# Transformer block: differential attention, windowed pooling and a 32-expert mixture

A Trainium2 kernel in raw Bass, and a series of changes to it. Each change is traced through the code, then its result is given.

The kernel runs one block over 512 tokens as five concurrent engine programs that are ordered by hand-placed semaphores. After attention, pooling and routing, an expert loop of 16 trips with two experts each gathers token rows into `xg`, turns them on the PE, runs the gate-up matmuls from two alternating weight slots and the down matmuls from one, and scatters `y_rows` into `ys_dram`. SP loads weights, GpSimd issues the indirect gathers and scatters, ScalarE computes sigmoids and writes `y_rows`, and VectorE builds indices, clamps and evacuates PSUM. A second loop of up to 15 trips handles experts with more than 128 tokens. The counts `idx_ready`, `gathered`, `gu_done`, `yt_ready`, `y_turned`, `yr_ready` and `scattered` carry each block from engine to engine.

## The inputs

The reference program's inputs, by name, type and shape:

~~~text
x: float32 [1, 512, 1024]
positions: int32 [1, 512]
attn_norm_w: float32 [1, 1024]
w_in: float32 [1, 1024, 2048]
lambda_q1: float32 [1, 64]
lambda_k1: float32 [1, 64]
lambda_q2: float32 [1, 64]
lambda_k2: float32 [1, 64]
subln_w: float32 [1, 128]
pool_w: float32 [1, 4, 128, 128]
pool_scale: float32 [1, 512]
w_out: float32 [1, 1024, 1024]
ffn_norm_w: float32 [1, 1024]
router_w: float32 [1, 1024, 32]
router_b: float32 [1, 32]
w_gate_up: float32 [1, 32, 1024, 2048]
b_gate_up: float32 [1, 32, 2048]
w_down: float32 [1, 32, 1024, 1024]
b_down: float32 [1, 32, 1024]
final_norm_w: float32 [1024]
~~~

## The kernel

This version passes the check below. Parts that the changes do not touch are left out, as marked.

~~~python
import concourse.bass as bass
from concourse import mybir
from contextlib import ExitStack
import math
import numpy as np
F32 = mybir.dt.float32
BF16 = mybir.dt.bfloat16
I32 = mybir.dt.int32
U32 = mybir.dt.uint32
ALU = mybir.AluOpType
ACT = mybir.ActivationFunctionType
AX = mybir.AxisListType.X
P = 128
S = 512
D = 1024
TT = S // P
KT = D // P
HEADS = 4
QKD = 64
ROT = 16
WINDOWS = (2, 4, 8, 16)
POOL_ORDER = (3, 2, 1, 0)
NE = 32
TOPK = 4
F = D
FT = F // P
BLK = 128
MAX_EXTRA = 15
LAM_INIT = 0.8 - 0.6 * math.exp(0.0)
SCALE = QKD ** -0.5
EPS = 1e-5
ALPHA = 1.702
LIMIT = 7.0
THETA = 500000.0
NEG = -1.0e30
OUT_OF_TOKENS = 1024
OUT_OF_ROWS = 4096
# ... lines 38 to 41 left out
ROUND = 12582912.0
PI_SAFE = 3.1415925
LOOP_DVE = 2 * (3 + 2 + 2 * FT)
EXTRA_DVE = 1 + 2 + 3 + 2 * FT
class Count:
    def __init__(self, eng, sem):
        self.eng, self.sem, self.n, self.off = eng, sem, 0, None
    def tick(self, ins):
        ins.then_inc(self.sem, 1)
        self.n += 1
        return self
    def settle(self):
        if self.off is None:
            self.eng.wait_ge(self.sem, self.n)
        else:
            self.eng.wait_ge(self.sem, self.off + self.n)
def hybrid_block(nc, x, positions, attn_norm_w, w_in, lambda_q1, lambda_k1, lambda_q2, lambda_k2,
# ... lines 59 to 61 left out
    with ctx:
        def sb(name, shape, dt=F32):
            return ctx.enter_context(nc.sbuf_tensor(name, shape, dt))
        def sem(name):
            return ctx.enter_context(nc.semaphore(name))
# ... lines 67 to 83 left out
        slot_b = gu_slot[1][:, :, :].rearrange("p a b -> p (a b)")
        def part(flat, at, *dims):
            n = int(np.prod(dims))
            v = flat[:, at:at + n]
            if len(dims) == 1:
                return v
            names = "abcd"[:len(dims)]
            return v.rearrange("p (%s) -> p %s" % (" ".join(names), " ".join(names)),
                               **dict(zip(names, dims)))
        h_t = part(slot_a, 0, KT, S)
# ... lines 94 to 113 left out
        h2_t = part(sh, 9216, KT, P)
        xg = part(sh, 0, D)
        xe_t = part(sh, 1024, 2, KT, BLK)
        one_hot = part(sh, 3072, TT, BLK)
# ... lines 118 to 126 left out
        y_t = part(sh, 8192, KT, BLK)
        y_rows = part(sh, 9216, D)
        top8 = part(sh, 5888, TT, 8)
        top_idx = part(sh, 5920, TT, 8).bitcast(U32)
# ... lines 131 to 145 left out
        ov_cmp2 = part(sh, 7424, MAX_EXTRA, NE)
        sm = small[:, :]
        ss_x = sm[:, 0:4]
        rstd_x = sm[:, 4:8]
        neg_lam = sm[:, 8:9]
        mx = part(sm, 9, 2, 2)
        nbias = part(sm, 13, 2, 2)
        esum = part(sm, 17, 2, 2)
        rsum = part(sm, 21, 2, 2)
        coef = part(sm, 25, 2, 1)
        ss_o = part(sm, 27, TT, HEADS)
        rstd_o = part(sm, 43, TT, HEADS)
        half_neg = sm[:, 59:75]
        bias_now = part(sm, 75, 2, 24)
        gate_col = part(sm, 123, 2, 1)
        idx_src = sm[:, 125:127].bitcast(U32)
        idx_dst = sm[:, 127:129].bitcast(U32)
        next_gate = sm[:, 162:163]
        next_dst = sm[:, 163:164]
        spot_now = sm[:, 156:160]
        junk_f = sm[:, 160:161]
        row_id = sm[:, 161:162]
        edge = sm[:, 164:180]
        extra_e = counts_i[0:1, NE + 2:NE + 2 + MAX_EXTRA]
        ss_2 = sm[:, 130:134]
        rstd_2 = sm[:, 134:138]
        extra_base = sm[:, 138:138 + MAX_EXTRA]
        rows = part(sh, 7168, P)[0:36, :]
        rows_i = part(sh, 7296, P)[0:36, :].bitcast(I32)
        AN, FN, PS, SL, POS = 0, 8, 16, 20, 32
# ... lines 176 to 188 left out
        ps = ctx.enter_context(nc.psum_tensor("ps", [P, 8, 512], F32))
        def bank4(b):
            return ps[:, b, :].rearrange("p (a c) -> p a c", a=4)
        x2_dram = nc.dram_tensor("x2_dram", [S, D], F32).ap()
        xn_dram = nc.dram_tensor("xn_dram", [S, D], F32).ap()
        ys_dram = nc.dram_tensor("ys_dram", [TOPK * S, D], F32).ap()
# ... lines 195 to 275 left out
        idx_sum = sem("indices_summed")
        idx_ready = sem("indices_ready")
        gathered = sem("rows_gathered")
        x_turned = sem("expert_rows_turned")
        xe_ready = sem("expert_x_t_ready")
        gu_done = sem("gu_pair_done")
        g_ready = sem("gate_clamped")
        gu_evac = sem("gu_pair_evacuated")
        sig_ready = sem("sigmoid_ready")
        act_ready = sem("act_tile_ready")
        dn_used = sem("dn_chunk_used")
        yt_ready = sem("y_t_ready")
        y_turned = sem("y_turned")
        yr_ready = sem("y_rows_ready")
        scattered = sem("y_rows_scattered")
        all_scattered = sem("all_scattered")
        pool_touched = sem("pool_touched")
        ex_loaded = sem("extra_weights_loaded")
        ys_loaded = [sem(f"ys_loaded{i}") for i in range(TT)]
        fnw_loaded = sem("final_norm_w_loaded")
        moe_sum = sem("moe_summed")
        sumsq3 = sem("sumsq_final")
        rstd3_done = sem("rstd_final_done")
        out_ready = sem("out_tile_ready")
        out_stored = sem("out_stored")
        ys_sb = part(slot_a, 0, TT, TOPK, D)
        x2_sb = part(slot_b, 0, TT, D)
        fnw_sb = part(slot_b, 4096, D)
        sq3 = part(slot_b, 5120, D)
        block = ctx.enter_context(nc.Block())
        @block.sync
        def _(sp):
# ... lines 308 to 312 left out
            sp.dma_start(w_out_sb[:, :, :], w_out_v).then_inc(s_wout, 16)
            def load_gu(slot, e, signal):
                for c in range(4):
                    src = w_gu_v[e] if isinstance(e, int) else \
                        w_gu_v[bass.ds(e, 1)].rearrange("a p j c -> (a p) j c")
                    sp.dma_start(gu_slot[slot][:, 2 * c:2 * c + 2, :],
                                 src[:, 2 * c:2 * c + 2, :]).then_inc(signal, 16)
            def load_dn_chunk(c, e, signal):
                src = w_dn_v[e] if isinstance(e, int) else \
                    w_dn_v[bass.ds(e, 1)].rearrange("a p j c -> (a p) j c")
                sp.dma_start(dn_slot[:, 2 * c:2 * c + 2, :], src[:, 2 * c:2 * c + 2, :]).then_inc(signal, 16)
            sp.wait_ge(u_proj, 4)
            load_gu(1, 0, gu_loaded[1])
# ... lines 326 to 328 left out
            load_gu(0, 1, gu_loaded[0])
            with sp.Fori(0, NE // 2 - 1) as it:
                for s in range(2):
                    for c in range(4):
                        sp.wait_ge(dn_used, it * 8 + (4 * s + c + 1))
                        load_dn_chunk(c, it * 2 + s, dn_loaded[c])
                    sp.wait_ge(gu_done, it * 16 + (8 * s + 8))
                    load_gu(1 - s, it * 2 + (s + 2), gu_loaded[1 - s])
            for e in range(NE - 2, NE):
                for c in range(4):
                    sp.wait_ge(dn_used, 4 * e + c + 1)
                    load_dn_chunk(c, e, dn_loaded[c])
            sp.wait_ge(extra_ready, 1)
            n_extra = sp.value_load(counts_i[0:1, NE:NE + 1], min_val=0, max_val=MAX_EXTRA)
            with sp.Fori(0, MAX_EXTRA) as i:
                with sp.If(n_extra > i):
                    e = sp.value_load(extra_e[0:1, bass.ds(i, 1)], min_val=0, max_val=NE - 1)
                    sp.wait_ge(gu_done, i * FT + FT * NE)
                    load_gu(0, e, ex_loaded)
                    sp.wait_ge(dn_used, i * 4 + 4 * (NE + 1))
                    for c in range(4):
                        load_dn_chunk(c, e, ex_loaded)
            sp.wait_ge(all_scattered, 1)
            for i in range(TT):
                sp.dma_start(x2_sb[:, i, :], x2_tiles[i]).then_inc(ys_loaded[i], 16)
# ... lines 354 to 358 left out
            sp.wait_ge(out_stored, 16 * TT)
        @block.gpsimd
        def _(pool):
            seq = Count(pool, pool_seq)
            seq.tick(nc.gpsimd.memset(ident[:, :], 0.0))
            seq.tick(nc.gpsimd.memset(ident_h[:, :], 0.0))
            seq.tick(nc.gpsimd.memset(causal[:, :], 0.0))
            seq.tick(nc.gpsimd.memset(before[:, :], 1.0))
            nc.gpsimd.memset(ones_h[:, :], 1.0).then_inc(consts, 1)
            nc.gpsimd.memset(half_neg, -0.5).then_inc(consts, 1)
            nc.gpsimd.memset(ones_f, 1.0).then_inc(consts, 1)
            seq.settle()
            for t in (ident, ident_h):
                nc.gpsimd.affine_select(out=t[:, :], in_=t[:, :], compare_op=ALU.not_equal, fill=1.0,
                                        base=0, pattern=[[-1, P]], channel_multiplier=1).then_inc(consts, 1)
            nc.gpsimd.affine_select(out=causal[:, :], in_=causal[:, :], compare_op=ALU.is_ge, fill=NEG,
                                    base=0, pattern=[[-1, P]], channel_multiplier=1).then_inc(consts, 1)
            nc.gpsimd.affine_select(out=before[:, :], in_=before[:, :], compare_op=ALU.is_ge, fill=0.0,
                                    base=-1, pattern=[[1, P]], channel_multiplier=-1).then_inc(consts, 1)
            nc.gpsimd.iota(row_id, pattern=[[0, 1]], base=0, channel_multiplier=1,
                           allow_small_or_imprecise_dtypes=True).then_inc(consts, 1)
            nc.gpsimd.iota(iota_n[:, :], pattern=[[1, BLK]], base=0, channel_multiplier=0,
                           allow_small_or_imprecise_dtypes=True).then_inc(consts, 1)
            def rstd(sums, result, exponent, width, signal):
                seq.tick(nc.gpsimd.tensor_scalar(result, sums, 1.0 / width, EPS, ALU.mult, ALU.add))
                seq.settle()
                nc.gpsimd.tensor_tensor(result, result, exponent, ALU.pow).then_inc(signal, 1)
            pool.wait_ge(consts, 9)
            for i in range(TT):
                pool.wait_ge(sumsq, i + 1)
                rstd(ss_x[:, i:i + 1], rstd_x[:, i:i + 1], half_neg[:, 0:1], D, rstd_done)
            def o_rstds(i):
                pool.wait_ge(o_copied, 4 * i + 4)
                rstd(ss_o[:, i, :], rstd_o[:, i, :], half_neg[:, 0:4], P, o_rstd)
            pool.wait_ge(turned, 2)
            pool.wait_ge(lam_bc, 1)
            pool.dma_start(pool_w_sb, pool_w[0].rearrange("g c d -> c g d")).then_inc(s_poolw, 16)
            pool.wait_ge(rows_ready, 3)
            for n, g in enumerate(POOL_ORDER):
                w = WINDOWS[g]
                pool.wait_ge(u_ready, n + 1)
                bufs = [pool_tmp, pool_d[:, g, :]]
                src, step = u_t[:, g, :], 1
                while step < w:
                    dst = bufs[0]
                    seq.tick(nc.gpsimd.tensor_copy(dst[:, 0:step], src[:, 0:step]))
                    seq.tick(nc.gpsimd.tensor_tensor(dst[:, step:S], src[:, step:S], src[:, 0:S - step], ALU.add))
                    seq.settle()
                    src, step, bufs = dst, 2 * step, bufs[::-1]
                seq.tick(nc.gpsimd.tensor_tensor(src[:, 0:w], src[:, 0:w], edge[:, 0:w], ALU.mult))
                seq.tick(nc.gpsimd.tensor_scalar(src[:, w:S], src[:, w:S], 1.0 / w, 0.0, ALU.mult, ALU.add))
                seq.settle()
                nc.gpsimd.tensor_tensor(pool_d[:, g, :], src, u_t[:, g, :], ALU.subtract).then_inc(pooled, 1)
                pool.wait_ge(pooled, n + 1)
            for i in range(TT):
                o_rstds(i)
            for i in range(TT):
                pool.wait_ge(sumsq2, i + 1)
                rstd(ss_2[:, i:i + 1], rstd_2[:, i:i + 1], half_neg[:, 0:1], D, rstd2_done)
            pool.wait_ge(x2_stored, 16 * TT)
            pool.wait_ge(xn2_ready, TT)
            nc.gpsimd.memset(xg, 0.0).then_inc(tables, 1)
            pool.wait_ge(tables, 1)
            def touch(at, signal=pool_touched):
                return nc.gpsimd.tensor_tensor(sm[:, 180 + at:181 + at], half_neg[:, 0:1], half_neg[:, 0:1],
                                               ALU.add).then_inc(signal, 1)
            def gather(b, n_idx):
                pool.wait_ge(idx_ready, n_idx)
                touch(2)
                pool.indirect_dma_start(
                    out=xg, out_offset=None, in_=xn_dram,
                    in_offset=bass.IndirectOffsetOnAxis(ap=idx_src[:, b:b + 1], axis=0),
                    bounds_check=S - 1, oob_is_err=False).then_inc(gathered, 16)
            def scatter(b, n_rows):
                pool.wait_ge(yr_ready, n_rows)
                touch(b)
                pool.indirect_dma_start(
                    out=ys_dram, out_offset=bass.IndirectOffsetOnAxis(ap=idx_dst[:, b:b + 1], axis=0),
                    in_=y_rows, in_offset=None,
                    bounds_check=TOPK * S - 1, oob_is_err=False).then_inc(scattered, 16)
            pool.wait_ge(xn_stored, 16 * TT)
            gather(0, 1)
            with pool.Fori(0, NE // 2) as it:
                for s in range(2):
                    scatter(1 - s, it * 2 + (s + 1))
                    gather(1 - s, it * 2 + (s + 2))
            scatter(1, NE + 1)
            pool.wait_ge(extra_ready, 1)
            n_extra = pool.value_load(counts_i[0:1, NE:NE + 1], min_val=0, max_val=MAX_EXTRA)
            with pool.Fori(0, MAX_EXTRA) as i:
                with pool.If(n_extra > i):
                    gather(0, i + (NE + 2))
                    scatter(0, i + (NE + 2))
            pool.wait_ge(scattered, n_extra * 16 + 16 * (NE + 1))
            touch(3, all_scattered)
            for i in range(TT):
                pool.wait_ge(sumsq3, i + 1)
                rstd(ss_x[:, i:i + 1], rstd_x[:, i:i + 1], half_neg[:, 0:1], D, rstd3_done)
        @block.scalar
        def _(act):
            seq = Count(act, act_seq)
            for at, w, n in ((AN, attn_norm_w, 8), (FN, ffn_norm_w, 8), (PS, pool_scale, 4), (SL, subln_w, 1)):
                act.wait_ge(rows_ready, 1)
                act.dma_start(rows[at:at + n, :], w[0].rearrange("(a b) -> a b", b=P)).then_inc(s_small, 16)
            act.dma_start(rows_i[POS:POS + 4, :], positions[0].rearrange("(a b) -> a b", b=P)).then_inc(s_small, 16)
            act.dma_start(bias_rows[:, 0:2 * F], b_gate_up[0]).then_inc(s_bias, 16)
            act.dma_start(bias_rows[:, 2 * F:3 * F], b_down[0]).then_inc(s_bias, 16)
            for a, (q, k) in enumerate(((lambda_q1, lambda_k1), (lambda_q2, lambda_k2))):
                act.dma_start(lam_in[:, a, 0, :], q).then_inc(s_lam_in, 16)
# ... lines 468 to 480 left out
            def copy_qkt(n):
                s, i = divmod(n, TT)
                act.wait_ge(qk_turned, n + 1)
                nc.scalar.activation(qk_t[:, s, :, P * i:P * i + P], bank4(4 + n % 2), ACT.Copy).then_inc(qkt_ready, 1)
# ... lines 485 to 494 left out
            def take_o(n):
                i, h = divmod(n, HEADS)
                act.wait_ge(pv_done, n + 1)
                if n == 0:
                    act.wait_ge(roped, 8)
                seq.tick(nc.scalar.activation(o_sb[:, i, h, :], ps[:, 6, P * h:P * h + P], ACT.Copy))
                nc.scalar.activation(square_out[:, P * h:P * h + P], ps[:, 6, P * h:P * h + P], ACT.Square,
                                     accum_out=ss_o[:, i, h:h + 1]).then_inc(o_copied, 1)
# ... lines 503 to 541 left out
                nc.scalar.activation(gate4[:, i, :], top8[:, i, 0:TOPK], ACT.Exp, bias=neg_top[:, i:i + 1],
                                     accum_out=gate_sum[:, i:i + 1]).then_inc(gate_exp, 1)
            def sigmoid(b, n):
                act.wait_ge(g_ready, n)
                nc.scalar.activation(s_t[:, b, :], g_t[:, b, :], ACT.Sigmoid, scale=ALPHA).then_inc(sig_ready, 1)
            def take_rows(b, n):
                act.wait_ge(y_turned, n)
                nc.scalar.activation(y_rows, ps[:, 6:8, :].rearrange("p a b -> p (a b)"), ACT.Copy,
                                     scale=gate_col[:, b, 0:1]).then_inc(yr_ready, 1)
            with act.Fori(0, NE // 2) as it:
                for s in range(2):
                    for m in range(FT):
                        sigmoid(m % 2, it * 16 + (8 * s + m + 1))
                        if m == 1:
                            act.wait_ge(scattered, (it * 2 + s) * 16)
                            take_rows(1 - s, it * 2 + (s + 1))
            act.wait_ge(scattered, 16 * NE)
            take_rows(1, NE + 1)
            act.wait_ge(extra_ready, 1)
            n_extra = act.value_load(counts_i[0:1, NE:NE + 1], min_val=0, max_val=MAX_EXTRA)
            with act.Fori(0, MAX_EXTRA) as i:
                with act.If(n_extra > i):
                    for m in range(FT):
                        sigmoid(m % 2, i * 8 + (8 * NE + m + 1))
                    act.wait_ge(scattered, i * 16 + 16 * (NE + 1))
                    take_rows(0, i + (NE + 2))
            act.wait_ge(all_scattered, 1)
            act.dma_start(fnw_sb, final_norm_w.rearrange("(a n) -> a n", a=1).to_broadcast([P, D])).then_inc(fnw_loaded, 16)
            for i in range(TT):
                act.wait_ge(moe_sum, i + 1)
                if i:
                    act.wait_ge(sumsq3, i)
                nc.scalar.activation(sq3, x2_sb[:, i, :], ACT.Square,
                                     accum_out=ss_x[:, i:i + 1]).then_inc(sumsq3, 1)
        @block.vector
        def _(dve):
            V = nc.vector
            seq = Count(dve, dve_seq)
            V.memset(rows, 0.0).then_inc(rows_ready, 1)
# ... lines 581 to 590 left out
            def norm_x(i):
                dve.wait_ge(rstd_done, i + 1)
                if i >= 2:
                    dve.wait_ge(xn_turned, i - 1)
                V.tensor_scalar(xn1_sb[:, i % 2, :], x_sb[:, i, :], rstd_x[:, i:i + 1], None, ALU.mult).then_inc(xn_ready, 1)
# ... lines 596 to 643 left out
            for n in range(8):
# ... lines 645 to 652 left out
                seq.tick(V.tensor_tensor(rb[:, :, 0:8], src[:, :, 8:16], si[:, :, 0:8], ALU.mult))
                seq.tick(V.tensor_tensor(rb[:, :, 8:16], src[:, :, 0:8], si[:, :, 8:16], ALU.mult))
                seq.settle()
                V.tensor_tensor(dst[:, :, 0:16], ra, rb, ALU.add).then_inc(roped, 1)
            def evac_mix(n):
                w = P * (n // HEADS + 1)
                dve.wait_ge(mix_turned, n + 1)
                V.tensor_copy(mix_t[:, n % 2, 0:w], ps[:, 4 + n % 2, 0:w]).then_inc(mixt_ready, 1)
            for n in range(16):
                b, w = n % 2, P * (n // HEADS + 1)
                dve.wait_ge(scored, n + 1)
                seq.tick(V.reduce_max(mx[:, b, :], ps[:, 2 * b:2 * b + 2, 0:w], AX))
                seq.settle()
                V.tensor_scalar(nbias[:, b, :], mx[:, b, :], -SCALE, None, ALU.mult).then_inc(maxed, 1)
                if n >= 2:
                    evac_mix(n - 2)
                dve.wait_ge(exped, 2 * n + 2)
                seq.tick(V.reciprocal(rsum[:, b, :], esum[:, b, :]))
                seq.settle()
                V.tensor_tensor(coef[:, b, :], rsum[:, b, 1:2], neg_lam, ALU.mult).then_inc(coefed, 1)
                dve.wait_ge(scaled, n + 1)
                V.scalar_tensor_tensor(mix[:, b, 0:w], probs[:, b, 0, 0:w], rsum[:, b, 0:1], probs[:, b, 1, 0:w],
                                       ALU.mult, ALU.add).then_inc(mixed, 1)
            evac_mix(14)
            evac_mix(15)
            def take_cat(i):
                dve.wait_ge(o_turned, i + 1)
                V.tensor_scalar(cat_t[:, 0:4, P * i:P * i + P], bank4(4 + i % 2), vec_t[:, SL:SL + 1],
                                1.0 - LAM_INIT, ALU.mult, ALU.mult).then_inc(cat_attn, 1)
            for i in range(TT):
                dve.wait_ge(o_rstd, i + 1)
                V.tensor_tensor(o_sb[:, i], o_sb[:, i], rstd_o[:, i, :, None].to_broadcast([P, HEADS, P]),
                                ALU.mult).then_inc(o_normed, 1)
                if i:
                    take_cat(i - 1)
            take_cat(TT - 1)
            for i in range(TT):
                dve.wait_ge(out_proj, i + 1)
# ... lines 691 to 747 left out
            seq.tick(V.tensor_scalar(spot, spot, -1.0, None, ALU.add))
            seq.tick(V.tensor_copy(counts_i[0:1, 0:NE], ps[0:1, 5, 0:NE]))
            seq.tick(V.tensor_copy(count_f, ps[:, 5, 0:NE]))
            seq.settle()
            def hot(e):
                src = spot[:, :, e:e + 1] if isinstance(e, int) else spot[:, :, bass.ds(e, 1)]
                V.tensor_tensor(one_hot, iota_n[:, None, :].to_broadcast([P, TT, BLK]),
                                src.to_broadcast([P, TT, BLK]), ALU.is_equal).then_inc(hot_ready, 1)
            def take_indices(b, n):
                dve.wait_ge(idx_sum, n)
                seq.tick(V.tensor_copy(next_gate, ps[:, 4, 1:2]))
                seq.tick(V.tensor_scalar(next_dst, ps[:, 4, 2:3], float(OUT_OF_ROWS), None, ALU.add))
                V.tensor_scalar(idx_src[:, b:b + 1], ps[:, 4, 0:1], float(OUT_OF_TOKENS), None,
                                ALU.add).then_inc(idx_ready, 1)
            def start_block(b, e, n_before, n_touched):
                dve.wait_ge(scattered, n_before)
                dve.wait_ge(pool_touched, n_touched)
                seq.settle()
                seq.tick(V.tensor_copy(gate_col[:, b, :], next_gate))
                seq.tick(V.tensor_copy(idx_dst[:, b:b + 1], next_dst))
                src = bias_t[:, e, :] if isinstance(e, int) else \
                    bias_t[:, bass.ds(e, 1), :].rearrange("p a c -> p (a c)")
                seq.tick(V.tensor_copy(bias_now[:, b, :], src))
                seq.settle()
            def take_x(b, n):
                dve.wait_ge(x_turned, n)
                V.tensor_tensor(xe_t[:, b], ps[:, 4:6, :].rearrange("p a (c n) -> p (a c) n", c=4),
                                vec_t[:, FN:FN + 8, None].to_broadcast([P, KT, BLK]), ALU.mult).then_inc(xe_ready, 1)
            def take_y(b, n):
                dve.wait_ge(dn_used, n * 4)
                V.tensor_tensor(y_t, ps[:, 2:4, :].rearrange("p a (c n) -> p (a c) n", c=4),
                                bias_now[:, b, 16:24, None].to_broadcast([P, KT, BLK]), ALU.add).then_inc(yt_ready, 1)
            def clamp(b, s, m, n):
                dve.wait_ge(gu_done, n)
                V.tensor_scalar(g_t[:, b, :], ps[:, b, 0:BLK], bias_now[:, s, m:m + 1], LIMIT,
                                ALU.add, ALU.min).then_inc(g_ready, 1)
                V.tensor_scalar(u1_t[:, b, :], ps[:, b, BLK:2 * BLK], bias_now[:, s, FT + m:FT + m + 1], -LIMIT,
                                ALU.add, ALU.max).then_inc(gu_evac, 1)
            def finish_act(b, m, n):
                dve.wait_ge(gu_evac, n + 2)
                seq.tick(V.tensor_scalar(u2_t[:, b, :], u1_t[:, b, :], LIMIT, 1.0, ALU.min, ALU.add))
                dve.wait_ge(sig_ready, n)
                seq.tick(V.tensor_tensor(s_t[:, b, :], g_t[:, b, :], s_t[:, b, :], ALU.mult))
                seq.settle()
                V.tensor_tensor(act_t[:, m, :], u2_t[:, b, :], s_t[:, b, :], ALU.mult).then_inc(act_ready, 1)
            seq.tick(V.memset(bias_now[:, 1, :], 0.0))
            seq.tick(V.memset(gate_col[:, 1, :], 0.0))
            seq.tick(V.memset(junk_f, float(OUT_OF_ROWS)))
            seq.settle()
            seq.tick(V.tensor_copy(idx_dst[:, 1:2], junk_f))
            seq.settle()
            dve.wait_ge(x2_stored, 16 * TT)
            dve.wait_ge(x2_ready, TT)
            dve.sem_inc(gu_evac, 2)
            hot(0)
            take_indices(0, 1)
            seq.tick(V.tensor_scalar(over, count_f, float(BLK), None, ALU.is_gt))
            seq.settle()
            for j in (2, 3):
                seq.tick(V.scalar_tensor_tensor(over, count_f, float(BLK * j), over, ALU.is_gt, ALU.add))
                seq.settle()
            seq.tick(V.memset(zero32, 0.0))
            seq.settle()
            seq.tick(V.tensor_tensor_scan(over_sum, over, zero32, 0.0, ALU.add, ALU.add))
            seq.settle()
            seq.tick(V.tensor_tensor(ov_cmp, over_sum[:, None, :].to_broadcast([P, MAX_EXTRA, NE]),
                                     iota_n[:, 0:MAX_EXTRA, None].to_broadcast([P, MAX_EXTRA, NE]), ALU.is_le))
            seq.settle()
            seq.tick(V.reduce_sum(ov_e, ov_cmp, AX))
# ... lines 817 to 823 left out
            seq.tick(V.tensor_scalar(extra_base, extra_base, 1.0, float(BLK), ALU.add, ALU.mult))
            seq.tick(V.tensor_copy(extra_e, ov_e[0:1, :]))
            seq.settle()
            V.tensor_copy(counts_i[0:1, NE:NE + 1], over_sum[0:1, NE - 1:NE]).then_inc(extra_ready, 1)
            take_x(0, 1)
            dve.wait_ge(extra_ready, 1)
            n0 = seq.n
            per = 0
            with dve.Fori(0, NE // 2) as it:
                seq.off = it * LOOP_DVE
                for s in range(2):
                    def ex(k, c):
                        return it * (2 * k) + (k * s + c)
                    take_y(1 - s, ex(1, 1))
                    start_block(s, it * 2 + s, (it * 2 + s) * 16, it * 4 + (2 * s + 1))
                    for m in range(FT):
                        b = m % 2
                        clamp(b, s, m, ex(FT, m + 1))
                        if m:
                            finish_act(1 - b, m - 1, ex(FT, m))
                        if m == 1:
                            hot(it * 2 + (s + 1))
                        if m == 3:
                            take_indices(1 - s, ex(1, 2))
                    take_x(1 - s, ex(1, 2))
                    finish_act(1, FT - 1, ex(FT, FT))
                per = seq.n - n0
            assert per == LOOP_DVE, per
            seq.n, seq.off = n0 + LOOP_DVE * (NE // 2), None
            take_y(1, NE + 1)
            seq.settle()
            n_extra = dve.value_load(counts_i[0:1, NE:NE + 1], min_val=0, max_val=MAX_EXTRA)
            n1 = seq.n
            with dve.Fori(0, MAX_EXTRA) as i:
                with dve.If(n_extra > i):
                    seq.off = i * EXTRA_DVE
                    e = dve.value_load(extra_e[0:1, bass.ds(i, 1)], min_val=0, max_val=NE - 1)
                    dve.wait_ge(pool_touched, i * 2 + (2 * NE + 2))
                    seq.tick(V.tensor_scalar(spot_now, spot[:, :, bass.ds(e, 1)].rearrange("p i a -> p (i a)"),
                                             extra_base[:, bass.ds(i, 1)], None, ALU.subtract))
                    seq.settle()
                    V.tensor_tensor(one_hot, iota_n[:, None, :].to_broadcast([P, TT, BLK]),
                                    spot_now[:, :, None].to_broadcast([P, TT, BLK]),
                                    ALU.is_equal).then_inc(hot_ready, 1)
                    dve.wait_ge(yr_ready, i + (NE + 1))
                    dve.wait_ge(scattered, i * 16 + 16 * (NE + 1))
                    take_indices(0, i + (NE + 2))
                    start_block(0, e, i * 16 + 16 * (NE + 1), i * 2 + (2 * NE + 2))
                    take_x(0, i + (NE + 2))
                    for m in range(FT):
                        clamp(m % 2, 0, m, i * FT + (FT * NE + m + 1))
                        finish_act(m % 2, m, i * FT + (FT * NE + m + 1))
                    take_y(0, i + (NE + 2))
                    per = seq.n - n1
            assert per == EXTRA_DVE, per
            seq.off = n_extra * EXTRA_DVE
            seq.n = n1
            def finish_tile(i):
                dve.wait_ge(rstd3_done, i + 1)
                V.scalar_tensor_tensor(x2_sb[:, i, :], x2_sb[:, i, :], rstd_x[:, i:i + 1], fnw_sb,
                                       ALU.mult, ALU.mult).then_inc(out_ready, 1)
            for i in range(TT):
# ... lines 886 to 897 left out
        def _(pe):
            MM = nc.tensor.matmul
            TR = nc.tensor.transpose
# ... lines 901 to 918 left out
            def turn_qk(n):
                s, i = divmod(n, TT)
                pe.wait_ge(roped, n + 1)
                if n < 2:
                    pe.wait_ge(ht_ready, 2 * TT)
                else:
                    pe.wait_ge(qkt_ready, n - 1)
                for h in range(HEADS):
                    mm = TR(bank4(4 + n % 2)[:, h, :], qk_tok[:, s, i, P * h:P * h + P], ident[:, :])
                mm.then_inc(qk_turned, 1)
# ... lines 929 to 966 left out
            def turn_mix(n):
                i = n // HEADS
                pe.wait_ge(mixed, n + 1)
                if n < 2:
                    pe.wait_ge(qkt_ready, 8)
                else:
                    pe.wait_ge(mixt_ready, n - 1)
                for kb in range(i + 1):
                    mm = TR(bank4(4 + n % 2)[:, kb, :], mix[:, n % 2, P * kb:P * kb + P], ident[:, :])
                mm.then_inc(mix_turned, 1)
            def pv(n):
                i, h = divmod(n, HEADS)
                pe.wait_ge(mixt_ready, n + 1)
                if n == 0:
                    pe.wait_ge(v_ready, TT)
                else:
                    pe.wait_ge(o_copied, n)
                for kb in range(i + 1):
                    mm = MM(ps[:, 6, P * h:P * h + P], mix_t[:, n % 2, P * kb:P * kb + P],
                            v_sb[:, kb, P * h:P * h + P], start=(kb == 0), stop=(kb == i))
                mm.then_inc(pv_done, 1)
# ... lines 988 to 1053 left out
            pe.wait_ge(x2_ready, TT)
            pe.sem_inc(dn_used, 4)
            pe.wait_ge(mask_ready, 1)
            pe.wait_ge(h2_ready, TT)
# ... lines 1058 to 1064 left out
            def sum_indices(e, n):
                pe.wait_ge(hot_ready, n)
                for i in range(TT):
                    r = table[:, i, e, :] if isinstance(e, int) else \
                        table[:, i, bass.ds(e, 1), :].rearrange("p a c -> p (a c)")
                    mm = MM(ps[:, 4, 0:3], one_hot[:, i, :], r, start=(i == 0), stop=(i == TT - 1))
                mm.then_inc(idx_sum, 1)
            def turn_x(n, n16):
                pe.wait_ge(gathered, n16)
                pe.wait_ge(idx_ready, n)
                for j in range(KT):
                    mm = TR(bank4(4 + j // 4)[:, j % 4, :], xg[:, P * j:P * j + P], ident[:, :])
                mm.then_inc(x_turned, 1)
            def turn_y(n):
                pe.wait_ge(yt_ready, n)
                pe.wait_ge(yr_ready, n - 1)
                for j in range(KT):
                    mm = TR(bank4(6 + j // 4)[:, j % 4, :], y_t[:, j, :], ident[:, :])
                mm.then_inc(y_turned, 1)
            def gate_up(slot, xb, m, width, n):
                b = m % 2
                pe.wait_ge(gu_evac, n)
                for half in range(2):
                    for j in range(KT):
                        c = F * half + P * m
                        mm = MM(ps[:, b, BLK * half:BLK * half + width], gu_slot[slot][:, j, c:c + P],
                                xe_t[:, xb, j, 0:width], start=(j == 0), stop=(j == KT - 1))
                mm.then_inc(gu_done, 1)
                return mm
            def down(f, width, n_act):
                pe.wait_ge(act_ready, n_act)
                for d in range(KT):
                    mm = MM(bank4(2 + d // 4)[:, d % 4, 0:width], dn_slot[:, f, P * d:P * d + P],
                            act_t[:, f, 0:width], start=(f == 0 and d % 4 == 0), stop=(f == FT - 1),
                            skip_group_check=True)
                return mm
            sum_indices(0, 1)
            turn_x(1, 16)
            pe.wait_ge(extra_ready, 1)
            with pe.Fori(0, NE // 2) as it:
                for s in range(2):
                    slot = 1 - s
                    def ex(k, c):
                        return it * (2 * k) + (k * s + c)
                    pe.wait_ge(gu_loaded[slot], it * 64 + 64)
                    pe.wait_ge(xe_ready, ex(1, 1))
                    count = pe.value_load(counts_i[0:1, bass.ds(it * 2 + s, 1)], min_val=0, max_val=S)
                    def work(width):
                        for m in range(FT):
# ... lines 1114 to 1116 left out
                            if m == 2:
                                sum_indices(it * 2 + (s + 1), ex(1, 2))
                            if m == FT - 2:
                                turn_x(ex(1, 2), (it * 2 + (s + 2)) * 16)
                        for f in range(FT):
                            if f % 2 == 0:
# ... lines 1123 to 1133 left out
            turn_y(NE + 1)
            n_extra = pe.value_load(counts_i[0:1, NE:NE + 1], min_val=0, max_val=MAX_EXTRA)
            with pe.Fori(0, MAX_EXTRA) as i:
                with pe.If(n_extra > i):
                    e = pe.value_load(extra_e[0:1, bass.ds(i, 1)], min_val=0, max_val=NE - 1)
                    sum_indices(e, i + (NE + 2))
# ... lines 1140 to 1149 left out
_INS = ["x", "positions", "attn_norm_w", "w_in", "lambda_q1", "lambda_k1", "lambda_q2", "lambda_k2",
        "subln_w", "pool_w", "pool_scale", "w_out", "ffn_norm_w", "router_w", "router_b",
        "w_gate_up", "b_gate_up", "w_down", "b_down", "final_norm_w"]
def kernel(**inputs):
# ... lines 1154 to 1159 left out
    for name in _INS:
        a = _np.ascontiguousarray(inputs[name])
        arrays[f"in_{name}"] = a
        args.append(nc.dram_tensor(f"in_{name}", a.shape, _mybir.dt.from_np(a.dtype), kind="ExternalInput").ap())
    args.append(nc.dram_tensor("out_dram", (1, S, D), _mybir.dt.float32, kind="ExternalOutput").ap())
    hybrid_block(nc, *args)
    r = _run(nc, [arrays], core_ids=[0])
    return r.results[0]["out_dram"]
~~~

## The check

Each version is built for the chip and then run in the instruction-level simulator with its race detector on. The run must end, and the outputs must be finite and agree with the reference within bounds. A version can fail by a data race (a PSUM bank conflict among them), a semaphore race, a deadlock, NaN or inf, wrong values, a read of memory that it has not written, or a refusal by the build. The simulator fills memory that was never written with NaN and refuses most reads of bytes that still belong to an earlier tile.

## Change 1, to the kernel above

This one passes the check and is taken as given; a later change starts from it.

~~~diff
--- before.py
+++ after.py
@@ -430,13 +430,16 @@
                     in_offset=bass.IndirectOffsetOnAxis(ap=idx_src[:, b:b + 1], axis=0),
                     bounds_check=S - 1, oob_is_err=False).then_inc(gathered, 16)
             def scatter(b, n_rows):
-                pool.wait_ge(yr_ready, n_rows)
+                pool.wait_ge(yr_ready, n_rows + 1)
                 touch(b)
                 pool.indirect_dma_start(
                     out=ys_dram, out_offset=bass.IndirectOffsetOnAxis(ap=idx_dst[:, b:b + 1], axis=0),
                     in_=y_rows, in_offset=None,
                     bounds_check=TOPK * S - 1, oob_is_err=False).then_inc(scattered, 16)
             pool.wait_ge(xn_stored, 16 * TT)
+            pool.wait_ge(idx_ready, 1)
+            pool.dma_start(y_rows[:, 0:P], xg[:, 0:P]).then_inc(scattered, 16)
+            pool.wait_ge(scattered, 16)
             gather(0, 1)
             with pool.Fori(0, NE // 2) as it:
                 for s in range(2):
@@ -449,7 +452,7 @@
                 with pool.If(n_extra > i):
                     gather(0, i + (NE + 2))
                     scatter(0, i + (NE + 2))
-            pool.wait_ge(scattered, n_extra * 16 + 16 * (NE + 1))
+            pool.wait_ge(scattered, n_extra * 16 + 16 * (NE + 2))
             touch(3, all_scattered)
             for i in range(TT):
                 pool.wait_ge(sumsq3, i + 1)
@@ -553,9 +556,9 @@
                     for m in range(FT):
                         sigmoid(m % 2, it * 16 + (8 * s + m + 1))
                         if m == 1:
-                            act.wait_ge(scattered, (it * 2 + s) * 16)
+                            act.wait_ge(scattered, it * 32 + 16 * (s + 1))
                             take_rows(1 - s, it * 2 + (s + 1))
-            act.wait_ge(scattered, 16 * NE)
+            act.wait_ge(scattered, 16 * (NE + 1))
             take_rows(1, NE + 1)
             act.wait_ge(extra_ready, 1)
             n_extra = act.value_load(counts_i[0:1, NE:NE + 1], min_val=0, max_val=MAX_EXTRA)
@@ -799,6 +802,7 @@
             dve.wait_ge(x2_stored, 16 * TT)
             dve.wait_ge(x2_ready, TT)
             dve.sem_inc(gu_evac, 2)
+            dve.sem_inc(yr_ready, 1)
             hot(0)
             take_indices(0, 1)
             seq.tick(V.tensor_scalar(over, count_f, float(BLK), None, ALU.is_gt))
@@ -835,7 +839,7 @@
                     def ex(k, c):
                         return it * (2 * k) + (k * s + c)
                     take_y(1 - s, ex(1, 1))
-                    start_block(s, it * 2 + s, (it * 2 + s) * 16, it * 4 + (2 * s + 1))
+                    start_block(s, it * 2 + s, it * 32 + 16 * (s + 1), it * 4 + (2 * s + 1))
                     for m in range(FT):
                         b = m % 2
                         clamp(b, s, m, ex(FT, m + 1))
@@ -865,10 +869,10 @@
                     V.tensor_tensor(one_hot, iota_n[:, None, :].to_broadcast([P, TT, BLK]),
                                     spot_now[:, :, None].to_broadcast([P, TT, BLK]),
                                     ALU.is_equal).then_inc(hot_ready, 1)
-                    dve.wait_ge(yr_ready, i + (NE + 1))
-                    dve.wait_ge(scattered, i * 16 + 16 * (NE + 1))
+                    dve.wait_ge(yr_ready, i + (NE + 2))
+                    dve.wait_ge(scattered, i * 16 + 16 * (NE + 2))
                     take_indices(0, i + (NE + 2))
-                    start_block(0, e, i * 16 + 16 * (NE + 1), i * 2 + (2 * NE + 2))
+                    start_block(0, e, i * 16 + 16 * (NE + 2), i * 2 + (2 * NE + 2))
                     take_x(0, i + (NE + 2))
                     for m in range(FT):
                         clamp(m % 2, 0, m, i * FT + (FT * NE + m + 1))
@@ -1077,7 +1081,7 @@
                 mm.then_inc(x_turned, 1)
             def turn_y(n):
                 pe.wait_ge(yt_ready, n)
-                pe.wait_ge(yr_ready, n - 1)
+                pe.wait_ge(yr_ready, n)
                 for j in range(KT):
                     mm = TR(bank4(6 + j // 4)[:, j % 4, :], y_t[:, j, :], ident[:, :])
                 mm.then_inc(y_turned, 1)
~~~

## Change 2, to the kernel above

~~~diff
--- before.py
+++ after.py
@@ -553,9 +553,9 @@
                     for m in range(FT):
                         sigmoid(m % 2, it * 16 + (8 * s + m + 1))
                         if m == 1:
-                            act.wait_ge(scattered, (it * 2 + s) * 16)
+                            act.wait_ge(scattered, it * 32 + 16 * (s + 1))
                             take_rows(1 - s, it * 2 + (s + 1))
-            act.wait_ge(scattered, 16 * NE)
+            act.wait_ge(scattered, 16 * (NE + 1))
             take_rows(1, NE + 1)
             act.wait_ge(extra_ready, 1)
             n_extra = act.value_load(counts_i[0:1, NE:NE + 1], min_val=0, max_val=MAX_EXTRA)
~~~

The change raises the counts of `scattered` for which ScalarE waits before `take_rows`, by 16 in both halves of the expert loop and after it. Two things are to be checked: whether `scattered` can reach 16 before the first `take_rows` has raised `yr_ready`, and whether `16 * (NE + 1)` can be reached before `take_rows(1, NE + 1)` has run.

`scattered` rises by 16 in `scatter`. The first call is `scatter(1, 1)`, which starts with a wait for `yr_ready` at 1. `yr_ready` is raised by `take_rows`, and the first of those is `take_rows(1, 1)`, at `it` = 0, `s` = 0, `m` = 1. ScalarE now meets `act.wait_ge(scattered, it * 32 + 16 * (s + 1))` in front of it, a wait for 16. Both counts are 0: ScalarE needs the scatter, and GpSimd needs the `take_rows` behind ScalarE's wait.

The other engines run dry. ScalarE has issued two sigmoids, so `sig_ready` stays at 2. VectorE reaches `m` = 3, clamps, and stops in `finish_act(0, 2, 3)`, which waits for 3. `gu_evac` then holds 2 from `dve.sem_inc(gu_evac, 2)` and 4 from the clamps, and PE's `gate_up` gets no further counts.

After the loop, `16 * (NE + 1)` means 33 scatters. The 33rd is `scatter(1, NE + 1)`, which waits for the `yr_ready` that `take_rows(1, NE + 1)` would raise behind this wait. That is a second circle of the same form; the loop's first trip closes the first one earlier.

Verdict: it deadlocks.

Result: the version deadlocked.

~~~text
DeadlockException: Deadlock detected!
simulate(): machine quiescent with 42 timeline(s) still parked — deadlock:
  core 0 I-1580: parked on SemWait { wait: SyncWait { sync_type: semaphore, id: 190, ant_name: Some("sigmoid_ready"), wait_mode: sem_ge_reg, wait_value: None, wait_reg: Some("DVE_tmp_1542") }, receive_overhead_ns: 7 }
  core 0 I-1582: parked on DeviceAcquire { device: Engine { engine: DVE, component: WAIT_STAGE }, role: OTHER, parts: DeviceParts { mask: 65535, mode: 0 } }
  core 0 I-3259: parked on DeviceAcquire { device: Engine { engine: PE, component: WAIT_STAGE }, role: OTHER, parts: DeviceParts { mask: 65535, mode: 0 } }
[cut]
~~~

## Change 3, to the kernel above

~~~diff
--- before.py
+++ after.py
@@ -449,7 +449,7 @@
                 with pool.If(n_extra > i):
                     gather(0, i + (NE + 2))
                     scatter(0, i + (NE + 2))
-            pool.wait_ge(scattered, n_extra * 16 + 16 * (NE + 1))
+            pool.wait_ge(scattered, n_extra * 16 + 16 * (NE + 2))
             touch(3, all_scattered)
             for i in range(TT):
                 pool.wait_ge(sumsq3, i + 1)
@@ -1077,7 +1077,7 @@
                 mm.then_inc(x_turned, 1)
             def turn_y(n):
                 pe.wait_ge(yt_ready, n)
-                pe.wait_ge(yr_ready, n - 1)
+                pe.wait_ge(yr_ready, n)
                 for j in range(KT):
                     mm = TR(bank4(6 + j // 4)[:, j % 4, :], y_t[:, j, :], ident[:, :])
                 mm.then_inc(y_turned, 1)
~~~

The change raises GpSimd's final wait on `scattered` by 16 and makes `turn_y` wait for `yr_ready` at `n` instead of `n - 1`. Two things are to be checked: whether the scatters issued bring `scattered` to `n_extra * 16 + 16 * (NE + 2)`, and whether `yr_ready` can reach `n` before `turn_y(n)` has raised `y_turned`.

GpSimd issues one scatter in each of the 32 steps of the expert loop, then `scatter(1, NE + 1)`, then one per extra block. That is 33 + `n_extra` scatters of 16 counts each. The final wait asks for `n_extra * 16 + 16 * (NE + 2)`, which is 34 + `n_extra` scatters, so it could never be met. It stands after both loops, however, and another wait is reached long before it.

`turn_y(n)` now meets `pe.wait_ge(yr_ready, n)` before its transposes. `yr_ready` reaches n through the n-th `take_rows`, whose first line is `act.wait_ge(y_turned, n)`. `y_turned` reaches n through the last transpose of `turn_y(n)`, which stands behind the new wait. At the first call both counts are 0: PE waits for ScalarE's rows, and ScalarE waits for PE's transposes.

PE's program is in order, so no later `gate_up` raises `gu_done`, and VectorE stops in `clamp` at `dve.wait_ge(gu_done, n)`. GpSimd stops in `scatter(1, 1)`, which needs `yr_ready` at 1. The circle closes in the first expert block.

Verdict: it deadlocks.

Result: the version deadlocked.

~~~text
DeadlockException: Deadlock detected!
simulate(): machine quiescent with 25 timeline(s) still parked — deadlock:
  core 0 I-1538: parked on SemWait { wait: SyncWait { sync_type: semaphore, id: 187, ant_name: Some("gu_pair_done"), wait_mode: sem_ge_reg, wait_value: None, wait_reg: Some("DVE_tmp_1535") }, receive_overhead_ns: 7 }
  core 0 I-1539: parked on DeviceAcquire { device: Engine { engine: DVE, component: WAIT_STAGE }, role: OTHER, parts: DeviceParts { mask: 65535, mode: 0 } }
  core 0 I-1541: parked on DeviceAcquire { device: Engine { engine: DVE, component: WAIT_STAGE }, role: OTHER, parts: DeviceParts { mask: 65535, mode: 0 } }
  core 0 I-3118: parked on DeviceAcquire { device: Engine { engine: PE, component: WAIT_STAGE }, role: OTHER, parts: DeviceParts { mask: 65535, mode: 0 } }
[cut]
~~~

## Change 4, on top of change 1

~~~diff
--- before.py
+++ after.py
@@ -566,7 +566,7 @@
                 with act.If(n_extra > i):
                     for m in range(FT):
                         sigmoid(m % 2, i * 8 + (8 * NE + m + 1))
-                    act.wait_ge(scattered, i * 16 + 16 * (NE + 1))
+                    act.wait_ge(scattered, i * 16 + 16 * (NE + 2))
                     take_rows(0, i + (NE + 2))
             act.wait_ge(all_scattered, 1)
             act.dma_start(fnw_sb, final_norm_w.rearrange("(a n) -> a n", a=1).to_broadcast([P, D])).then_inc(fnw_loaded, 16)
~~~

The change raises by 16 the count of `scattered` for which ScalarE waits before `take_rows` in the extra-block loop. Two things are to be checked: whether the added DMA and the scatters already released bring `scattered` to `i * 16 + 16 * (NE + 2)` before that `take_rows` runs, and whether that count covers the last scatter reading `y_rows` before it is overwritten.

In the version it starts from, the added DMA gives `scattered` its first 16, and `dve.sem_inc(yr_ready, 1)` gives `yr_ready` its first count. Before extra block i, ScalarE has run `take_rows` 33 + i times, so `yr_ready` reaches 34 + i. Scatter number 33 + i waits for `n_rows + 1`, which is 34 + i. The gather ahead of it on GpSimd needs `idx_ready` at 33 + i, which VectorE raised one block earlier. Nothing that this scatter needs stands behind the new wait. The DMA and 33 + i scatters make 34 + i completions, exactly `i * 16 + 16 * (NE + 2)`, so the wait is met.

`take_rows(0, i + (NE + 2))` overwrites `y_rows`, and the last reader before it is scatter 33 + i. The next scatter needs `yr_ready` at 35 + i, which this very `take_rows` raises, so it cannot lend counts early. The threshold is therefore reached only with all 16 increments of scatter 33 + i present, and the Trainium skill's DMA page says that the full count means that all data has landed.

Verdict: it passes the check.

Result: the version passed the check.

## Change 5, to the kernel above

~~~diff
--- before.py
+++ after.py
@@ -858,7 +858,6 @@
                 with dve.If(n_extra > i):
                     seq.off = i * EXTRA_DVE
                     e = dve.value_load(extra_e[0:1, bass.ds(i, 1)], min_val=0, max_val=NE - 1)
-                    dve.wait_ge(pool_touched, i * 2 + (2 * NE + 2))
                     seq.tick(V.tensor_scalar(spot_now, spot[:, :, bass.ds(e, 1)].rearrange("p i a -> p (i a)"),
                                              extra_base[:, bass.ds(i, 1)], None, ALU.subtract))
                     seq.settle()
~~~

The change deletes VectorE's wait on `pool_touched` at the head of each extra block, before `spot_now` and `one_hot` are written. Two things are to be checked: whether the preceding `sum_indices` has finished reading `one_hot` when it is rewritten, and whether the waits that remain before `take_indices` keep `idx_src[:, 0:1]` intact until the last gather from it has completed.

`one_hot` is read by the matmuls of `sum_indices`, and the last of them raises `idx_sum`. In the last loop step VectorE runs `take_indices(0, 33)`, which waits for `idx_sum` at 33; extra block i - 1 waits for it at i + 33. VectorE has thus seen the previous reader finish before it reaches the head of block i. `spot_now` is written and read by VectorE alone, with `seq.settle()` between write and read, and its earlier reader produced the `one_hot` which that `idx_sum` covers.

`take_indices(0, i + (NE + 2))` overwrites `idx_src[:, 0:1]`, last used by gather number i + 33. Ahead of it stays `dve.wait_ge(scattered, i * 16 + 16 * (NE + 1))`, the full count of 33 + i scatters. Scatter 34 + i cannot contribute, since its rows come out of this block. GpSimd issues gather i + 33 before scatter i + 33. By the Trainium skill's DMA page, for a DMA issued from GpSimd all 16 engines post a strongly ordered increment that lands only after every earlier write from that engine. VectorE has also passed the previous block's `take_x`, which waits for `x_turned` at i + 33, and `turn_x` raises that behind its wait on `gathered`. The gather's rows have landed, so its indices have been used.

Verdict: it passes the check.

Result: the version passed the check.
